# A change to a kernel

A Trainium2 kernel in Tile. Each change is traced through the code before it is run; then its result is given, and at the end why.

## The inputs

From the reference program:

~~~python
D_MODEL = 1024
BATCH = 1
SEQ = 256
DEPTH = 2
CTX_LEN = 256
GRID_W = 64
N_MIXERS = 2
FFN_DIM = 2816
N_FOURIER_GROUPS = 4
FOURIER_GROUP_DIM = D_MODEL // N_FOURIER_GROUPS
RET_HEADS = 4
RET_QK_DIM = D_MODEL // RET_HEADS
RET_V_DIM = 2 * D_MODEL // RET_HEADS
RET_QK_TOTAL = RET_HEADS * RET_QK_DIM
RET_V_TOTAL = RET_HEADS * RET_V_DIM
RET_IN_DIM = 2 * RET_QK_TOTAL + 2 * RET_V_TOTAL
RET_CHUNK = 128
ROPE_BASE = 10000.0
N_MOD = 9
NORM_EPS = 1e-6
N_FOURIER_LAYERS = (DEPTH + N_MIXERS - 1) // N_MIXERS
N_RET_LAYERS = DEPTH // N_MIXERS
D_FF = 2816
HG_DK = 128
HG_HEADS = D_MODEL // HG_DK
HG_DV = D_MODEL // HG_HEADS
HG_WK = HG_HEADS * HG_DK
HG_WV = HG_HEADS * HG_DV
HG_CHUNK = 64
ATT_PATTERNS = ((128, 1), (512, 4), (2048, 16))
ATT_GROUPS = 3
ATT_HEADS = 4
ATT_DH = 128
ATT_W = ATT_GROUPS * ATT_HEADS * ATT_DH
ATT_OUT = ATT_HEADS * ATT_DH
ROPE_THETA = 10000.0
EPS = 1e-6
P_IN = sum(SPLIT_SIZES)
_drawn_inputs = setup_inputs
def setup_inputs(seed=0):
    out = dict(first_inputs(seed))
    for name, value in second_inputs(seed + 1).items():
        if name != "x":
            out[name + "_2"] = value
    return out
def setup_inputs(seed=0):
    import zlib
    import numpy as np
    out = dict(_drawn_inputs(seed))
    spreads = {}
    factors = {'ada_b': 2.926,
     'norm_g': 4.055,
     'four_b': 8.0,
     'hgrn_lb_logits_2': 3.436,
     'attn_q_norm_2': 8.0,
     'attn_k_norm_2': 8.0}
    for name, (base, spread) in spreads.items():
        noise = np.random.default_rng([zlib.crc32(name.encode()), seed]).standard_normal(out[name].shape)
        drawn = base * np.exp(spread * noise) if base else spread * noise
        out[name] = __import__('jax').numpy.asarray(drawn.astype(out[name].dtype))
    for name, factor in factors.items():
        out[name] = (out[name] * factor).astype(out[name].dtype)
    return out
~~~

## The kernel

This version passes the check below. Parts that the changes do not touch are left out, as marked.

~~~python
import numpy as np
from collections import deque
from contextlib import ExitStack
import concourse.bass as bass
import concourse.tile as tile
from concourse import mybir
from concourse._compat import with_exitstack
F32 = mybir.dt.float32
F32R = mybir.dt.float32r
I32 = mybir.dt.int32
U8 = mybir.dt.uint8
AF = mybir.ActivationFunctionType
OP = mybir.AluOpType
# ... lines 14 to 16 left out
KT = 8
N1 = 512
N2 = 256
FF = 2816
FT = FF // 128
EPS = 1e-6
NRAW = 4
NSLOT = 44
NMM = 6
VEC = [("c", 8), ("c_ctx", 8), ("ada_b", 144), ("norm_g", 48), ("final_g", 8), ("four_b", 8),
# ... lines 27 to 34 left out
def const_tables():
# ... lines 36 to 49 left out
    row = np.repeat(np.arange(4, dtype=f), 64)
    col = np.tile(np.arange(64, dtype=f), 4)
    a = np.concatenate([row[:, None] * inv, col[:, None] * inv], axis=1).astype(f)
# ... lines 53 to 74 left out
class Ker:
    def __init__(self, tc, I, out, plan):
        self.tc, self.nc, self.I, self.out = tc, tc.nc, I, out
        self.V, self.A, self.T = self.nc.vector, self.nc.scalar, self.nc.tensor
        self.free = deque(range(NSLOT))
        self.where = {}
        self.peak = 0
        self.plan = plan
        self.asked = []
        self.ndma = self.nspl = self.nget = 0
        self.wget, self.wsplit, self.hold = -1, 0, None
        self.rawt, self.splt = {}, {}
        self.bg = deque()
# ... lines 88 to 93 stand in the diff
        self.raw = ctx.enter_context(tc.tile_pool(name="raw", bufs=NRAW))
        self.wsp = ctx.enter_context(tc.tile_pool(name="wsp", bufs=3))
        self.tmpp = ctx.enter_context(tc.tile_pool(name="tmpp", bufs=4))
        self.ar = ctx.enter_context(tc.tile_pool(name="ar", bufs=1))
        self.stp = ctx.enter_context(tc.tile_pool(name="stp", bufs=2))
        self.psp = ctx.enter_context(tc.tile_pool(name="psp", bufs=NMM, space=PSUM))
        self.pax = ctx.enter_context(tc.tile_pool(name="pax", bufs=8 - NMM, space=PSUM))
    def alloc(self, shape, dt=F32):
        i = self.free.popleft()
# ... lines 103 to 107 left out
    def rel(self, *ts):
        for t in ts:
            i, _ = self.where.pop(id(t))
            self.free.append(i)
    def tmp(self, shape, dt=F32):
        return self.tmpp.tile(shape, dt, name="tmp", tag="tmp")
# ... lines 114 to 117 left out
    def _dma(self, i):
        src, raw = self.plan[i]
        t = self.raw.tile([128, 2048], F32, name="raw", tag="raw")
        n = src.shape[1] * src.shape[2]
        v = t[:, :n].rearrange("p (k c) -> p k c", k=src.shape[1])
        self.nc.sync.dma_start(v, src)
        self.rawt[i] = (t, v, n)
    def _split(self, i):
        src, raw = self.plan[i]
        if raw:
# ... lines 128 to 131 left out
        self.A.activation(wh[:, :n], t[:, :n], AF.Copy)
        self.V.tensor_sub(wl[:, :n], t[:, :n], wh[:, :n].bitcast(F32))
        k = src.shape[1]
# ... lines 135 to 147 left out
    def get(self, src, raw=False):
        self.asked.append((src, raw))
        i = self.nget
        self.nget += 1
        if self.plan is None:
            return (self.nc, self.nc) if not raw else self.nc
        assert self.plan[i] == (src, raw) or str(self.plan[i]) == str((src, raw))
        if not raw:
            self.wget += 1
        self.pump()
        if raw:
            return self.rawt.pop(i)[1]
        return self.splt.pop(i)
    def getw(self, w, k0, k1, c0, c1):
        return self.get(w.rearrange("(k p) m -> p k m", p=128)[:, k0:k1, c0:c1])
    def tick(self):
        if self.urgent:
            f = self.urgent.popleft()
# ... lines 166 to 177 stand in the diff
        while self.pend:
            self.pend.popleft()()
    def mm3(self, ps, ah, al, bh, bl, first, last):
        T = self.T
        T.matmul(ps, ah, bh, start=first, stop=False)
        T.matmul(ps, ah, bl, start=False, stop=False)
        T.matmul(ps, al, bh, start=False, stop=last)
    def split_to(self, h, l, src):
        self.A.activation(h, src, AF.Copy)
# ... lines 187 to 197 stand in the diff
            V.scalar_tensor_tensor(y, a, 1.5, y, OP.add, OP.mult)
        return y
class Split:
    def __init__(self, K, nt, n):
        self.K, self.n, self.per = K, n, 512 // n
        self.hs, self.ls = [], []
        self.grow(nt)
    def grow(self, nt):
        K, n = self.K, self.n
        cnt = -(-nt // self.per)
        self.hs += [K.alloc([128, self.per, n], F32R) for _ in range(cnt)]
        self.ls += [K.alloc([128, self.per, n], F32R) for _ in range(cnt)]
    def h(self, k, a=0, b=None):
        return self.hs[k // self.per][:, k % self.per, a:b or self.n]
    def l(self, k, a=0, b=None):
        return self.ls[k // self.per][:, k % self.per, a:b or self.n]
    def rel(self):
        self.K.rel(*[t for t in self.hs + self.ls if t is not None])
# ... lines 216 to 218 left out
class Many:
    def __init__(self, K, nt, n, dt=F32):
        self.K, self.n, self.per = K, n, 512 // n
        cnt = -(-nt // self.per)
        self.ts = [K.alloc([128, self.per, n], dt) for _ in range(cnt)]
    def __call__(self, k, a=0, b=None):
        return self.ts[k // self.per][:, k % self.per, a:b or self.n]
    def rel(self):
        self.K.rel(*self.ts)
# ... lines 228 to 235 left out
LAT, CTX = slice(0, 256), slice(256, 512)
STREAM = (LAT, CTX)
class Model(Ker):
    def consts(self):
        nc, V = self.nc, self.V
        self.vec = self.cst.tile([128, NVEC], F32, name="vec")
        nc.scalar.dma_start(self.vec, self.I["vecs"])
        self.ident = self.cst.tile([128, 128], F32, name="ident")
        nc.scalar.dma_start(self.ident, self.I["ident"])
        self.x = self.cst.tile([128, KT, N1], F32, name="x")
        self.ada_begin()
        xv = self.I["xT"].rearrange("(k p) t -> p k t", p=128)
        nc.scalar.dma_start(self.x[:, :, LAT], xv[:, :, LAT])
# ... lines 249 to 253 left out
        self.rb = self.cst.tile([128, N2], F32, name="rb")
        self.sqs = self.cst.tile([128, N1], F32, name="sqs")
        self.mod = self.cst.tile([128, 72, 2], F32, name="mod")
        self.ca = self.cst.tile([128, 24, 2], F32, name="ca")
# ... lines 258 to 263 left out
    def v(self, name, off=0, n=8):
        return self.vec[:, VOFF[name] + off:VOFF[name] + off + n]
    def ada_first(self, ch):
        V, A, T = self.V, self.A, self.T
        w = self.I["ada_n"].rearrange("(k p) m -> p k m", p=128)
        pa = self.aux([128, 256])
        for k in range(0, KT, 2):
            r = self.get(w[:, k:k + 2, ch * D:(ch + 1) * D], raw=True)
# ... lines 272 to 276 left out
        sb = self.tmp([128, 256])
        A.activation(sb, pa, AF.Copy)
# ... lines 279 to 281 left out
        bias = self.v("ada_b", 8 * ch).rearrange("p (j i) -> p i j", i=2)
        m = self.mod[:, 8 * ch:8 * ch + 8, :].rearrange("p (j i) s -> p i j s", i=2)
        for s in range(2):
            src = pt.rearrange("p i (j q) -> p i j q", j=4)[:, :, :, s]
            V.tensor_tensor(m[:, :, :, s], src, bias, OP.add)
        self.ada_use(0, ch)
    def ada_use(self, l, ch):
        V = self.V
        g = ch // 3
        if ch % 3 == 1:
            ng = self.v("norm_g", 24 * l + 8 * g)
            for s in range(2):
                V.scalar_tensor_tensor(self.ca[:, 8 * g:8 * g + 8, s], self.mod[:, 8 * ch:8 * ch + 8, s],
                                       1.0, ng, OP.add, OP.mult)
        if ch in (2, 8):
            V.tensor_scalar(self.cm[:, (ch // 8) * 8:(ch // 8) * 8 + 8, :],
                            self.mod[:, 8 * ch:8 * ch + 8, :], 0.5, None, OP.mult)
    def ada_begin(self):
        self.cb = []
        for n in ("c", "c_ctx"):
            t = [self.alloc([128, 512]) for _ in range(2)]
            src = self.I[n + "_row"]
            for i in range(2):
                self.nc.scalar.dma_start(t[i], bass.AP(tensor=src.tensor, offset=src.offset + 512 * i,
                                                       ap=[[0, 128], [1, 512]])
                                         if self.plan is not None else None)
            self.cb.append(t)
        self.bg.append(lambda: [self.A.activation(t, t, AF.Silu) for tt in self.cb for t in tt])
    def ada_steps(self, l, ch):
# ... lines 311 to 340 stand in the diff
            q = sqs
        else:
            q = self.tmp([128, c.stop - c.start])
        if scale is None:
            self.A.activation(q, src, AF.Square)
# ... lines 346 to 353 stand in the diff
                          start=True, stop=True)
        return pc
    def rstd(self, c):
        return self.rsqrt(self.mean_sq(self.sqs[:, c]), 2)
    def bcast(self, pb, r, n):
# ... lines 359 to 365 stand in the diff
        def one():
            st["r"] = self.rstd(c)
        def tiles(d0, d1):
            def f():
                if d0 == 0:
# ... lines 371 to 388 stand in the diff
            e = slice(128 * m, 128 * m + 128)
            self.mm3(ps, wh[:, k - k0, e], wl[:, k - k0, e], X.h(k - j0, c.start, c.stop),
                     X.l(k - j0, c.start, c.stop), first and k == k0, last and k == k1 - 1)
    def gemm_n(self, ps, u, X, tt, k0=0, k1=KT):
        wh, wl = u
        for k in range(k0, k1):
# ... lines 395 to 401 stand in the diff
            G = Gs[f0] = Split(self, f1 - f0, N1)
            for f in range(f0, f1, 2):
                ug = self.getw(wg, 0, KT, 128 * f, 128 * f + 256)
                pg = [self.mm() for _ in range(2)]
                if f == 0:
                    self.hold = self.wget
                    uu = self.getw(wu, 0, KT, 128 * f, 128 * f + 256)
                    pu = [self.mm() for _ in range(2)]
                    for c in STREAM:
                        for u, p in ((ug, pg), (uu, pu)):
                            for m in range(2):
                                self.gemm_t(p[m][:, c], u, H, m, c, 0, KT, True, True)
# ... lines 414 to 416 left out
                    for m in range(2):
                        self.ffn_act(G, m, pg[m], pu[m], N1)
                    continue
                for m in range(2):
                    self.gemm_t(pg[m], ug, H, m, both, 0, KT, True, True)
                    self.tick()
                uu = self.getw(wu, 0, KT, 128 * f, 128 * f + 256)
                for m in range(2):
                    pu = self.mm()
                    self.gemm_t(pu, uu, H, m, both, 0, KT, True, True)
                    self.ffn_act(G, f - f0 + m, pg[m], pu, N1)
                    self.tick()
            self.flush()
        def down(f0, f1):
            G = Gs[f0]
            ks = ((f0, f0 + 5), (f0 + 5, f1)) if f1 - f0 > 8 else ((f0, f1),)
            for mp in range(4):
                pd = [self.mm() for _ in range(2)]
                for k0, k1 in ks:
                    u = self.getw(wd, k0, k1, 256 * mp, 256 * mp + 256)
                    for m in range(2):
                        self.gemm_t(pd[m], u, G, m, both, k0, k1, k0 == f0, k1 == f1, f0)
                        if k1 == f1:
                            self.resid(2 * mp + m, pd[m], gate, both)
                        self.tick()
            G.rel()
        up(0, 10)
        down(0, 10)
# ... lines 445 to 452 stand in the diff
        for s in range(2):
            e = slice(max(c.start, STREAM[s].start), min(c.stop, STREAM[s].stop))
# ... lines 455 to 479 stand in the diff
        n = N2 + 2 if shift else N2
        cx, c = slice(0, n), slice(0, N2)
        for hi, (f0, f1) in enumerate(self.HALVES):
            G = Split(self, f1 - f0, N2)
            for f in range(f0, f1, 2):
                ug = self.getw(wg, 0, KT, 128 * f, 128 * f + 256)
                pg = [self.mm([128, n]) for _ in range(2)]
                for m in range(2):
                    self.gemm_t(pg[m], ug, X, m, cx, 0, KT, True, True)
                    self.tick()
                uu = self.getw(wu, 0, KT, 128 * f, 128 * f + 256)
                for m in range(2):
                    pu = self.mm([128, n])
                    self.gemm_t(pu, uu, X, m, cx, 0, KT, True, True)
                    self.ffn_act(G, f - f0 + m, pg[m], pu, N2, self.rb, shift)
# ... lines 495 to 497 left out
            self.flush()
            km = (f0 + f1) // 2
            for mp in range(4):
                pd = [self.mm([128, N2]) for _ in range(2)]
                for k0, k1 in ((f0, km), (km, f1)):
                    u = self.getw(wd, k0, k1, 256 * mp, 256 * mp + 256)
                    for m in range(2):
                        self.gemm_t(pd[m], u, G, m, c, k0, k1, k0 == f0, k1 == f1, f0)
# ... lines 506 to 510 left out
            G.rel()
    def ffn_act(self, G, f, pg, pu, n, rb=None, shift=False):
        V, A = self.V, self.A
        sg = self.tmp([128, n])
        g = self.tmp([128, n])
# ... lines 516 to 518 left out
        elif shift:
            b = self.stp.tile([128, 2], F32, name="sh", tag="sh", bufs=4)
# ... lines 521 to 523 left out
            A.activation(sg, sg, AF.Silu, bias=b[:, 0:1])
            V.tensor_mul(g, pu[:, :n], rb)
            V.scalar_tensor_tensor(g, g, b[:, 1:2], sg, OP.add, OP.mult)
# ... lines 527 to 531 left out
        A.activation(G.h(f), g, AF.Copy)
        self.flush()
        self.defer(lambda: V.tensor_sub(G.l(f), g, G.h(f).bitcast(F32)))
    def resid_half(self, d, ps):
        self.V.scalar_tensor_tensor(self.x[:, d, LAT], ps, 0.5, self.x[:, d, LAT], OP.mult, OP.add)
    def dft_load(self):
        nc = self.nc
        r1 = [self.alloc([128, 512]) for _ in range(2)]
        r2 = self.alloc([128, 2, 256])
        for i in range(2):
            nc.scalar.dma_start(r1[i], self.I["dft1"][:, i])
        nc.scalar.dma_start(r2, self.I["dft2"])
        h = [self.alloc([128, 512], F32R) for _ in range(2)]
        l = [self.alloc([128, 512], F32R) for _ in range(2)]
        h2, l2 = self.alloc([128, 2, 256], F32R), self.alloc([128, 2, 256], F32R)
        for i in range(2):
            self.split_to(h[i], l[i], r1[i])
        self.split_to(h2, l2, r2)
        self.rel(*r1, r2)
        self.dft = (h, l, h2, l2)
    def fourier(self, H, g_next):
        V, A, T = self.V, self.A, self.T
        th, tl, sh, sl = self.dft
        Ys = [Split(self, 0, N2) for _ in range(2)]
        steps = [(g, s) for s in range(2) for g in range(4)]
        UV = {}
        def one(g, s):
            uh = [self.alloc([128, 512], F32R) for _ in range(2)]
            ul = [self.alloc([128, 512], F32R) for _ in range(2)]
            for tt in range(2):
                ps = self.mm()
                for dt in range(2):
                    k, c = 2 * g + dt, 256 * s + 128 * tt
                    self.mm3(ps, H.h(k, c, c + 128), H.l(k, c, c + 128), th[dt], tl[dt], dt == 0, dt == 1)
# ... lines 566 to 568 left out
            if s == 1:
                H.rel_k(2 * g)
                H.rel_k(2 * g + 1)
# ... lines 572 to 578 left out
                    c = slice(128 * mt, 128 * mt + 128)
                    e = slice(256 + 128 * mt, 384 + 128 * mt)
                    self.mm3(ps, uh[nt][:, c], ul[nt][:, c], th[nt][:, :256], tl[nt][:, :256], nt == 0, False)
                    self.mm3(ps, uh[nt][:, e], ul[nt][:, e], sh[:, nt], sl[:, nt], False, nt == 1)
                k = 2 * g + mt
                self.split_to(Y.h(k), Y.l(k), ps)
                self.tick()
            self.rel(*uh, *ul)
# ... lines 587 to 592 stand in the diff
        two(*steps[-1])
        h, l, h2, l2 = self.dft
        self.rel(*h, *l, h2, l2)
        w = self.I["four_w"][0]
        gate = lambda d, s: self.mod[:, 40 + d, s:s + 1]
        for i in range(2):
            u = self.getw(w, 0, 4, 512 * i, 512 * i + 512)
            for m in range(4):
                ps = self.mm()
                for s, c in enumerate(STREAM):
                    self.gemm_t(ps[:, c], u, Ys[s], m, LAT, 0, 4, True, True)
                self.resid(4 * i + m, ps, gate, slice(0, N1))
                self.tick()
        def evac(d, ps, c):
            s = c.start // 256
            t = self.tmp([128, 256])
            V.tensor_scalar(t, ps, self.v("four_b", d, 1), gate(d, s), OP.add, OP.mult)
# ... lines 610 to 613 left out
        H = self.by_stream(Shift, 4, w, None, g_next, evac)
        for Y in Ys:
            Y.rel()
        return H
    def ret_prep(self):
        nc, V = self.nc, self.V
        self.rr = [self.alloc([128, 2, 256]) for _ in range(2)]
        for i in range(2):
            nc.scalar.dma_start(self.rr[i], self.I["rrope"][:, 2 * i:2 * i + 2])
        self.dist = self.alloc([128, 2, 256])
        nc.scalar.dma_start(self.dist, self.I["dist"])
        src = self.I["ret_decay"]
        t = self.cst.tile([128, 4, 8], F32, name="dec")
        nc.scalar.dma_start(t[:, 0], bass.AP(tensor=src.tensor, offset=src.offset, ap=[[0, 128], [1, 8]])
                            if self.plan is not None else None)
        V.tensor_scalar(t[:, 1], t[:, 0], -1.0, None, OP.mult)
        V.tensor_tensor(t[:, 2], t[:, 0], t[:, 1], OP.max)
        V.tensor_scalar(t[:, 1], t[:, 2], -1.0, None, OP.mult)
        V.tensor_scalar(t[:, 3], t[:, 2], -256.0, None, OP.mult)
        self.dec = t
    def ret_mask(self, hd):
        V, A = self.V, self.A
# ... lines 636 to 639 left out
        t = self.tmp([128, 2, 256])
        V.tensor_scalar(ml, self.dist, 0.0, nd[:, f], OP.max, OP.mult)
        V.tensor_scalar(t, self.dist, 0.0, pd[:, b], OP.min, OP.mult)
# ... lines 643 to 647 left out
        A.activation(mc, self.dist, AF.Exp, bias=nd256[:, f], scale=nd[:, f])
        t2 = self.tmp([128, 2, 256])
        A.activation(t2, self.dist, AF.Exp, bias=nd256[:, b], scale=pd[:, b])
        V.tensor_add(mc, mc, t2)
        return ml, mc
    def rope(self, dst, ps, ct, st):
        V = self.V
        a, b = self.tmp([128, 2, 256]), self.tmp([128, 2, 256])
# ... lines 656 to 661 left out
    def retention(self, H, after):
        V, A, T = self.V, self.A, self.T
        wi, wo = self.I["ret_w_in"][0], self.I["ret_w_out"][0]
        gate = lambda d, s: self.mod[:, 40 + d, s:s + 1]
        def out_proj(hd, O, last):
            for mp in range(2):
                u = self.getw(wo, 4 * hd, 4 * hd + 4, 512 * mp, 512 * mp + 512)
                for m in range(4):
                    ps = self.mm([128, 256])
                    self.gemm_t(ps, u, O, m, LAT, 0, 4, True, True)
                    self.resid(4 * mp + m, ps, gate, LAT)
# ... lines 673 to 677 left out
        for hd in range(4):
# ... lines 679 to 681 left out
            for m in range(2):
                self.gemm_t(pq[m], uq, H, m, LAT, 0, KT, True, True)
# ... lines 684 to 690 left out
            for q in range(2):
# ... lines 692 to 694 left out
                for m in range(2):
                    ps = self.mm([128, 256])
                    self.gemm_t(ps, ug, H, m, LAT, 0, KT, True, True)
# ... lines 698 to 702 left out
            for m in range(2):
                self.gemm_t(pk[m], uk, H, m, slice(0, N1), 0, KT, True, True)
# ... lines 705 to 708 left out
            for m in range(2):
                A.activation(c32[:, m], pk[m][:, 256:], AF.Copy, scale=1.0 / 16)
# ... lines 711 to 715 left out
            def v_unit(q):
# ... lines 717 to 720 left out
                for tt in range(4):
                    ps = self.mm([128, 256])
                    self.gemm_n(ps, uv, H, tt)
# ... lines 724 to 726 left out
            def y_unit(v):
                vh, vl = v
                y = self.alloc([128, 2, 256])
                for e in range(2):
# ... lines 731 to 736 left out
                    A.activation(y[:, e], ps, AF.Copy)
# ... lines 738 to 742 left out
            for s in range(2):
                for jt in range(2):
# ... lines 745 to 748 left out
                    t = self.tmp([128, 256])
# ... lines 750 to 756 left out
            else:
# ... lines 758 to 760 left out
                H.rel()
# ... lines 762 to 769 left out
    def gnorm(self, yr, sg):
        V, A, T = self.V, self.A, self.T
        O = Split(self, 4, 256)
        st = {}
        def s1():
            sm = self.tmp([128, 256])
# ... lines 776 to 779 left out
        def means(src):
            pc = self.aux([128, 2])
            for i in range(2):
                T.matmul(pc[:, i:i + 1], src[:, 128 * i:128 * i + 128], self.oD[:, 1:2], start=True, stop=True)
            return pc
        def s2():
            mu = self.stp.tile([128, 2], F32, name="mu", tag="mu", bufs=2)
            V.tensor_copy(mu, means(st["sm"]))
            st["mu"] = mu
        def s3():
            pb = self.aux([128, 256])
            self.bcast(pb, st["mu"], 256)
            sq = [self.tmp([128, 2, 256]) for _ in range(2)]
            for i in range(4):
                y = yr[i // 2][:, i % 2]
                V.tensor_sub(y, y, pb)
# ... lines 796 to 803 left out
        def s5():
            pb = self.aux([128, 256])
            self.bcast(pb, st["r"], 256)
            for i in range(4):
                y = yr[i // 2][:, i % 2]
                V.tensor_mul(y, y, pb)
# ... lines 810 to 812 left out
        self.urgent.extend([s2, None, s3, None, None, s4, None, s5])
        return O
    def shifted_begin(self, g):
        self.X = Split(self, KT, N2 + 2)
        self.Xg = lambda d: self.ca[:, 8 * g + d, 0:1]
        for d in range(KT):
            b = self.mod[:, 24 * g + d, 0:1].to_broadcast([128, 2])
            self.A.activation(self.X.h(d, N2), b, AF.Copy)
            self.V.tensor_sub(self.X.l(d, N2), b, self.X.h(d, N2).bitcast(F32))
    def final_begin(self):
        V = self.V
        self.X = Split(self, KT, N2)
        self.fg = self.cst.tile([128, 8], F32, name="fg")
        V.tensor_mul(self.fg, self.v("final_g"), self.v("ffn1_norm_2"))
        self.Xg = lambda d: self.fg[:, d:d + 1]
# ... lines 828 to 835 stand in the diff
            pc = self.mean_sq(self.sqs[:, LAT])
            p2 = self.mean_sq(self.sq2)
            st["r1"] = r1 = self.rsqrt(pc, 2)
            t = self.stp.tile([128, 2, 2], F32, name="fr", tag="fr", bufs=1)
            V.tensor_mul(t[:, 0], r1, r1)
            V.tensor_mul(t[:, 0], t[:, 0], p2)
            r2 = self.rsqrt(t[:, 0], 2)
            self.rt = t[:, 1]
            V.tensor_mul(self.rt, r1, r2)
            self.rel(self.sq2)
        def two():
            pb = self.aux([128, N2])
            self.bcast(pb, self.rt, N2)
            self.A.activation(self.rb, pb, AF.Copy)
        def three():
            pb = self.aux([128, N2])
            self.bcast(pb, st["r1"], N2)
            for d in range(KT):
                V.scalar_tensor_tensor(self.x[:, d, LAT], self.x[:, d, LAT], self.v("final_g", d, 1), pb,
                                       OP.mult, OP.mult)
        self.urgent.extend([one, two, three])
        return self.X
    def pre_begin(self, name, l):
        self.X = Split(self, KT, N2)
        self.Xg = lambda d: self.v(name, 8 * l + d, 1)
    def pre(self, d):
# ... lines 862 to 870 stand in the diff
            pb = self.aux([128, N2])
            self.bcast(pb, self.rt, N2)
            self.A.activation(self.rb, pb, AF.Copy)
        self.urgent.extend([one, two])
        return self.X
    def b2_consts(self):
        nc, V, A = self.nc, self.V, self.A
        self.arope = self.x[:, 6:8, 256:].rearrange("p c (t d) -> p c t d", t=2)
        nc.scalar.dma_start(self.arope, self.I["arope"])
        self.amask = self.cst.tile([128, 2, 3, 128], F32, name="amask")
        nc.scalar.dma_start(self.amask, self.I["amask"])
# ... lines 882 to 884 left out
        for i in range(2):
            nc.scalar.dma_start(t[i], self.I["hmask"][:, 3 * i:3 * i + 3])
# ... lines 887 to 904 left out
        V.tensor_scalar(self.olb, self.lb, -1.0, 1.0, OP.mult, OP.add)
    COLS = dict(hq=0, hf=1024, hi=2048, hg=3072, aq=4096, ak=5632, av=7168, ga=8704, gb=9728)
    MIX = (("H", 0), ("H", 1), ("A", 0), ("H", 2), ("H", 3), ("A", 1), ("G", 0))
    def unit_t(self, X, n, off):
# ... lines 909 to 911 left out
        for m in range(2):
            self.gemm_t(ps[:, m], u, X, m, LAT, 0, KT, True, True)
# ... lines 914 to 923 left out
    def by_r(self, dst, ps):
        self.V.tensor_tensor(dst, ps, self.rb[:, None, :].to_broadcast([128, 2, 256]), OP.mult)
    def mixer(self, l, X):
        V, A, T, I = self.V, self.A, self.T, self.I
        self.w_in = I["w_in_2"][l]
        self.oa = Split(self, 0, N2)
        self.ob = Split(self, 0, N2)
        gq = [self.alloc([128, 3, 128]) for _ in range(2)]
        for i, n in enumerate(("attn_q_norm_2", "attn_k_norm_2")):
            src = self.I[n][l]
            self.nc.scalar.dma_start(gq[i].rearrange("p g d -> p (g d)"),
                                     bass.AP(tensor=src.tensor, offset=src.offset, ap=[[0, 128], [1, 384]])
                                     if self.plan is not None else None)
        self.gq = gq
        for kind, p in self.MIX:
            if kind == "H":
# ... lines 940 to 942 left out
            else:
                self.rel(*gq)
                sg = [Many(self, KT, N2) for _ in range(2)]
# ... lines 946 to 952 left out
        while self.bg:
            self.tick()
        for mp in range(4):
            u = self.getw(I["w_branch_a_2"][l], 0, KT, 256 * mp, 256 * mp + 256)
            ps = self.mm([128, 2, 256])
            for m in range(2):
                self.gemm_t(ps[:, m], u, self.oa, m, LAT, 0, KT, True, True)
            V.tensor_mul(sg[0].ts[mp], sg[0].ts[mp], ps)
        Mg = Split(self, KT, N2)
        for mq in range(2):
            u = self.getw(I["w_branch_b_2"][l], 0, 4, 512 * mq, 512 * mq + 512)
            for h in range(2):
                ps = self.mm([128, 2, 256])
                for m in range(2):
                    self.gemm_t(ps[:, m], u, self.ob, 2 * h + m, LAT, 0, 4, True, True)
# ... lines 968 to 976 left out
        for mp in range(4):
            u = self.getw(I["w_out_2"][l], 0, KT, 256 * mp, 256 * mp + 256)
            for m in range(2):
                ps = self.mm([128, 256])
                self.gemm_t(ps, u, Mg, m, LAT, 0, KT, True, True)
                d = 2 * mp + m
                V.tensor_add(self.x[:, d, :N2], ps, self.x[:, d, :N2])
# ... lines 984 to 986 left out
    def hgrn_in(self, l, p, X):
        V, A = self.V, self.A
        L, S, k, q, v, gt = [self.alloc([128, 2, 256]) for _ in range(6)]
        ps = self.unit_t(X, "hf", 256 * p)
        z = self.tmp([128, 2, 256])
        self.by_r(z, ps)
        A.activation(z, z, AF.Sigmoid)
        for m in range(2):
            d = 2 * p + m
            V.tensor_scalar(z[:, m], z[:, m], self.olb[:, l, d:d + 1], self.lb[:, l, d:d + 1], OP.mult, OP.add)
        V.tensor_scalar(k, z, -1.0, 1.0, OP.mult, OP.add)
# ... lines 998 to 1000 left out
        s = self.tmp([128, 2, 256])
# ... lines 1002 to 1006 left out
        for tt in range(2):
            A.activation(v[:, tt], ps[:, tt], AF.Copy, scale=self.rt[:, tt:tt + 1])
# ... lines 1009 to 1016 left out
    def hgrn_steps(self, p, L, S, k, q, v, gt):
        V, A, T = self.V, self.A, self.T
        LEV = (1, 2, 4, 8, 16, 32, 64, 128)
        st = {}
# ... lines 1021 to 1095 left out
        def out3():
            pb = self.aux([128, 512])
# ... lines 1098 to 1114 left out
    def attn_in(self, l, p, X):
        V, A = self.V, self.A
# ... lines 1117 to 1119 left out
        for kind in range(2):
            for g in range(3):
# ... lines 1122 to 1130 left out
                for tt in range(2):
                    for hd in range(2):
                        jk = self.tmpp.tile([128, 128], F32, name="jk", tag="jk", bufs=2)
# ... lines 1134 to 1152 left out
    def attn_steps(self, p, ss, QR, vv):
        V, A, T = self.V, self.A, self.T
        st = {}
        QT = {}
        def norm():
            rt = self.rt
            w = self.stp.tile([128, 3, 2], F32, name="aw", tag="aw")
            V.tensor_mul(w[:, 0], rt, rt)
            V.tensor_scalar(w[:, 0], w[:, 0], 1.0 / 128, None, OP.mult)
            s4 = ss.rearrange("p k g t h -> p (k g) t h")
            V.tensor_tensor(s4, s4, w[:, 0, None, :, None].to_broadcast([128, 6, 2, 2]), OP.mult)
            y = self.rsqrt(ss.rearrange("p k g t h -> p (k g t h)"), 24)
            y4 = y.rearrange("p (k t h) -> p k t h", k=6, t=2)
            V.tensor_tensor(s4, y4, rt[:, None, :, None].to_broadcast([128, 6, 2, 2]), OP.mult)
            V.tensor_scalar(s4[:, :3], s4[:, :3], 128.0 ** -0.5, None, OP.mult)
        def diag(kind, g):
            def f():
                qr = QR[kind, g]
                V.tensor_tensor(qr, qr, ss[:, kind, g, :, :, None].to_broadcast([128, 2, 2, 128]), OP.mult)
            return f
        def turn(kind, g):
            def f():
                qr = QR.pop((kind, g))
                pt = self.mm([128, 2, 2, 128])
                for hd in range(2):
                    for tt in range(2):
                        T.transpose(pt[:, hd, tt], qr[:, tt, hd], self.ident)
                self.rel(qr)
                t = self.alloc([128, 2, 256])
                A.activation(t, pt.rearrange("p h t q -> p h (t q)"), AF.Copy)
                QT[kind, g] = t
            return f
        BL = ((0, 0, 1), (1, 0, 0), (1, 1, 1))
        def scores(hd):
            def f():
                sm = [self.alloc([128, 3, 128]) for _ in range(3)]
                mx = self.stp.tile([128, 8], F32, name="mx", tag="mx")
                for i, (tb, sb, mk) in enumerate(BL):
                    ps = self.mm([128, 3, 128])
                    for g in range(3):
                        T.matmul(ps[:, g], QT[0, g][:, hd, 128 * tb:128 * tb + 128],
                                 QT[1, g][:, hd, 128 * sb:128 * sb + 128], start=True, stop=True)
                    V.tensor_tensor_reduce(sm[i].rearrange("p g s -> p (g s)"), ps.rearrange("p g s -> p (g s)"),
                                           self.amask[:, mk].rearrange("p g s -> p (g s)"), 1.0, -3e38,
                                           OP.add, OP.max, mx[:, i:i + 1])
                V.tensor_tensor(mx[:, 1:2], mx[:, 1:2], mx[:, 2:3], OP.max)
                V.tensor_scalar(mx[:, 0:2], mx[:, 0:2], -1.0, None, OP.mult)
                st["sm", hd], st["mx", hd] = sm, mx
            return f
        def soft(hd):
            def f():
                sm, mx = st["sm", hd], st["mx", hd]
                for i in range(3):
                    w = sm[i].rearrange("p g s -> p (g s)")
                    tb = min(i, 1)
                    A.activation(w, w, AF.Exp, bias=mx[:, tb:tb + 1], accum_out=mx[:, 3 + i:4 + i])
                V.tensor_add(mx[:, 4:5], mx[:, 4:5], mx[:, 5:6])
                V.reciprocal(mx[:, 6:8], mx[:, 3:5])
                for i in range(3):
                    V.tensor_scalar(sm[i], sm[i], mx[:, 6 + min(i, 1):7 + min(i, 1)], None, OP.mult)
                if hd == 1:
                    self.rel(*QT.values())
            return f
        def turnp(hd):
            def f():
                sm = st.pop(("sm", hd))
                pt = []
                for i, (tb, sb, mk) in enumerate(BL):
                    ps = self.mm([128, 3, 128])
                    for g in range(3):
                        T.transpose(ps[:, g], sm[i][:, g], self.ident)
                    t = self.alloc([128, 3, 128])
                    A.activation(t, ps, AF.Copy)
                    pt.append(t)
                self.rel(*sm)
                st["pt", hd] = pt
            return f
        def outs(hd):
            def f():
                if hd == 0:
                    st["po"] = self.aux([128, 2, 256])
                po, pt = st["po"], st.pop(("pt", hd))
                c = slice(128 * hd, 128 * hd + 128)
                for g in range(3):
                    T.matmul(po[:, hd, :128], vv[g][:, 0, c], pt[0][:, g], start=g == 0, stop=g == 2)
                for g in range(3):
                    for i in (1, 2):
                        T.matmul(po[:, hd, 128:], vv[g][:, i - 1, c], pt[i][:, g],
                                 start=(g == 0 and i == 1), stop=(g == 2 and i == 2))
                self.rel(*pt)
                if hd == 1:
                    self.ob.grow(2)
                    self.split_to(self.ob.hs[p], self.ob.ls[p], po)
                    self.rel(*vv)
# ... lines 1247 to 1254 left out
def small_inputs(inp):
# ... lines 1256 to 1261 left out
    return {"vecs": np.ascontiguousarray(vecs), "xT": np.ascontiguousarray(xT),
# ... lines 1263 to 1265 left out
            "ada_t": np.ascontiguousarray(aw.transpose(0, 2, 1)).reshape(2 * 9 * D, D)}
# ... lines 1267 to 1279 left out
def body(M, stop):
    I, out = M.I, M.out
# ... lines 1282 to 1284 left out
    def w(l, j):
        return I["ffn_w_gate"][l, j], I["ffn_w_up"][l, j], I["ffn_w_down"][l, j]
    M.consts()
    for s in range(2):
        for d in range(KT):
            M.stat(d, STREAM[s])
    H = Split(M, KT, N1)
    steps = M.norm_steps(0, 0, H)
    M.ada_first(0)
    steps[0]()
    M.ada_first(1)
    M.urgent.extend(steps[1:])
    M.drain_urgent()
    M.urgent.extend(M.norm_steps(0, 1, H, gap=1, per=4))
# ... lines 1299 to 1308 stand in the diff
    for l, ch in ((0, 8), (1, 0), (1, 1), (1, 2), (1, 3)):
        M.bg.extend(M.ada_steps(l, ch))
    H = M.ffn2s(H, *w(0, 1), half[1], 0)
    if upto == 2:
# ... lines 1313 to 1325 stand in the diff
            M.shifted = True
            M.shifted_begin(2)
        M.pre(d)
    M.retention(H, after)
    X = M.pre_end()
    if upto == 4:
        return dump()
    M.b2_consts()
    M.final_begin()
    def resid(d, ps):
        M.resid(d, ps, half[1], LAT)
# ... lines 1337 to 1344 left out
    for l in range(2):
        M.pre_begin("mix_norm_2", l)
        def ww(j):
            wi = I[f"ffn{j}_w_in_2"][l]
            return wi[:, :FF], wi[:, FF:], I[f"ffn{j}_w_out_2"][l]
# ... lines 1350 to 1359 left out
        else:
            M.ffn(X, *ww(2), M.resid_half, lambda d: M.nc.sync.dma_start(ov[:, d], M.x[:, d, :N2]))
@with_exitstack
def program(ctx, tc, I, out, stop=None):
    M = Model(Dummy(), I, out, None)
    M.cst = M.raw = M.wsp = M.tmpp = M.ar = M.stp = M.psp = M.pax = Dummy()
    body(M, stop)
    plan = M.asked
    M = Model(tc, I, out, plan)
# ... lines 1369 to 1374 left out
def kernel(**inputs):
# ... lines 1376 to 1379 left out
    I = {n: nc.dram_tensor("in_" + n, a.shape, mybir.dt.from_np(a.dtype), kind="ExternalInput").ap()
         for n, a in arrays.items()}
    out = nc.dram_tensor("out_xT", (D, N2), F32, kind="ExternalOutput").ap()
    with tile.TileContext(nc) as tc:
        program(tc, I, out)
    r = run_bass_kernel_spmd(nc, [{"in_" + n: a for n, a in arrays.items()}], core_ids=[0])
    return np.ascontiguousarray(r.results[0]["out_xT"].T)[None]
~~~

## The check

Each version is built for the chip and then run in the instruction-level simulator with its race detector on. The run must end, and the outputs must be finite and agree with the reference within bounds. A version can fail by a data race, a semaphore race, a deadlock, NaN or inf, wrong values, a read of memory that it has not written, or a refusal by the build. The simulator fills memory that was never written with NaN and refuses most reads of bytes that still belong to an earlier tile. Tile gives a tile its slot at its first write; tiles of one tag take their slots in the order in which the code first writes them, while other ready work may be reordered; a deadlock over slots is found when the kernel is built.

## Change 1, to the kernel above

~~~diff
--- before.py
+++ after.py
@@ -88,6 +88,7 @@
         self.urgent = deque()
         self.pend = deque()
         self.uid = 0
+        self.quiet = False
     def pools(self, ctx):
         tc = self.tc
         self.cst = ctx.enter_context(tc.tile_pool(name="cst", bufs=1))
@@ -166,12 +167,14 @@
             if f:
                 f()
         elif self.bg:
-            f = self.bg.popleft()
-            if f:
-                f()
+            if not self.quiet:
+                f = self.bg.popleft()
+                if f:
+                    f()
     def drain_urgent(self):
         while self.urgent:
             self.tick()
+        self.quiet = False
     def defer(self, fn):
         self.pend.append(fn)
     def flush(self):
@@ -187,11 +190,11 @@
         self.V.tensor_sub(l, src, h.bitcast(F32))
     def rsqrt(self, ms, n):
         V = self.V
-        t = self.tmpp.tile([128, 4, n], F32, name="nw", tag="nw", bufs=3)
-        w, h, y, a = t[:, 0], t[:, 1], t[:, 2], t[:, 3]
-        V.tensor_scalar(w, ms, EPS, None, OP.add)
-        V.tensor_scalar(y.bitcast(I32), w.bitcast(I32), -0.5, 1597463007.0, OP.mult, OP.add)
-        V.tensor_scalar(h, w, -0.5, None, OP.mult)
+        t = self.tmpp.tile([128, 3, n], F32, name="nw", tag="nw", bufs=3)
+        h, y, a = t[:, 0], t[:, 1], t[:, 2]
+        V.tensor_scalar(h, ms, EPS, -0.5, OP.add, OP.mult)
+        V.tensor_scalar(y.bitcast(I32), h.bitcast(I32), -0.5, float(0x5f3759df - 2 ** 30 - 2 ** 22), OP.mult,
+                        OP.add)
         for _ in range(3):
             V.tensor_mul(a, y, y)
             V.tensor_mul(a, a, h)
@@ -311,30 +314,29 @@
         V = self.V
         ns = 2 if (l == 0 or ch < 5) else 1
         st = {}
-        def part(q):
+        def part(q, j):
             def f():
-                row = 9216 * l + 1024 * ch + 256 * q
-                src = self.I["ada_t"][row:row + 256].rearrange("(j p) k -> p j k", p=128)
-                r = self.get(src, raw=True)
-                if q == 0:
-                    st["a"] = self.stp.tile([128, 8, 2, 2], F32, name="ada", tag="ada", bufs=2)
-                a = st["a"]
-                for j in range(2):
-                    for s in range(ns):
-                        for i in range(2):
-                            jk = self.tmpp.tile([128, 512], mybir.dt.bfloat16, name="jb", tag="jb", bufs=1)
-                            V.scalar_tensor_tensor(jk, r[:, j, 512 * i:512 * i + 512], 1.0, self.cb[s][i],
-                                                   OP.mult, OP.mult,
-                                                   accum_out=a[:, 2 * q + j, s, i:i + 1])
-                if q == 3:
+                if j == 0:
+                    row = 9216 * l + 1024 * ch + 256 * q
+                    src = self.I["ada_t"][row:row + 256].rearrange("(j p) k -> p j k", p=128)
+                    st["r"] = self.get(src, raw=True)
+                    if q == 0:
+                        st["a"] = self.stp.tile([128, 8, 2, 2], F32, name="ada", tag="ada", bufs=2)
+                r, a = st["r"], st["a"]
+                for s in range(ns):
+                    for i in range(2):
+                        jk = self.tmpp.tile([128, 512], mybir.dt.bfloat16, name="jb", tag="jb", bufs=1)
+                        V.scalar_tensor_tensor(jk, r[:, j, 512 * i:512 * i + 512], 1.0, self.cb[s][i],
+                                               OP.mult, OP.mult, accum_out=a[:, 2 * q + j, s, i:i + 1])
+                if q == 3 and j == 1:
                     for s in range(ns):
                         m = self.mod[:, 8 * ch:8 * ch + 8, s]
                         V.tensor_add(m, a[:, :, s, 0], a[:, :, s, 1])
                         V.tensor_add(m, m, self.v("ada_b", 72 * l + 8 * ch))
                     self.ada_use(l, ch)
             return f
-        return [f for q in range(4) for f in (part(q), None, None)]
-    def stat(self, d, c, sqs=None, scale=None):
+        return [f for q in range(4) for f in (part(q, 0), part(q, 1)) + ((None,) if q % 2 else ())]
+    def stat(self, d, c, sqs=None, scale=None, keep=False):
         src = self.x[:, d, c]
         sqs = self.sqs[:, c] if sqs is None else sqs
         if d == 0:
@@ -346,8 +348,11 @@
         else:
             self.A.activation(q, src, AF.Square, scale=scale)
         if d:
-            self.V.tensor_add(sqs, sqs, q)
+            if not keep:
+                self.flush()
+            self.defer(lambda: self.V.tensor_add(sqs, sqs, q))
     def mean_sq(self, sqs):
+        self.flush()
         pc = self.aux([128, 2])
         for i in range(2):
             self.T.matmul(pc[:, i:i + 1], sqs[:, 128 * i:128 * i + 128], self.oD[:, 0:1],
@@ -359,7 +364,7 @@
         for i in range(n // 128):
             self.T.transpose(pb[:, 128 * i:128 * i + 128], r[:, i:i + 1].to_broadcast([128, 128]),
                              self.ident)
-    def norm_steps(self, g, s, H, gap=2, per=2):
+    def norm_steps(self, g, s, H, wait=0, gap=2, per=2, xa=None):
         V, A = self.V, self.A
         c = STREAM[s]
         st = {}
@@ -371,18 +376,29 @@
                     st["pb"] = self.aux([128, 256])
                     self.bcast(st["pb"], st["r"], 256)
                 for d in range(d0, d1):
+                    sc, b = self.ca[:, 8 * g + d, s:s + 1], self.mod[:, 24 * g + d, s:s + 1]
+                    h, l = H.h(d, c.start, c.stop), H.l(d, c.start, c.stop)
+                    if xa:
+                        t = xa(d)
+                        V.tensor_mul(t, t, st["pb"])
+                        A.activation(h, t, AF.Identity, bias=b)
+                        self.flush()
+                        self.defer(lambda t=t, h=h, l=l, b=b: V.scalar_tensor_tensor(
+                            l, t, b, h.bitcast(F32), OP.add, OP.subtract))
+                        continue
                     t = self.tmp([128, 256])
                     V.tensor_mul(t, self.x[:, d, c], st["pb"])
-                    sc, b = self.ca[:, 8 * g + d, s:s + 1], self.mod[:, 24 * g + d, s:s + 1]
-                    h, l = H.h(d, c.start, c.stop), H.l(d, c.start, c.stop)
                     A.activation(h, t, AF.Identity, scale=sc, bias=b)
-                    V.tensor_scalar(t, t, sc, b, OP.mult, OP.add)
+                    f = self.tmp([128, 256])
+                    V.tensor_scalar(f, t, sc, b, OP.mult, OP.add)
                     self.flush()
-                    self.defer(lambda t=t, h=h, l=l: V.tensor_sub(l, t, h.bitcast(F32)))
+                    self.defer(lambda f=f, h=h, l=l: V.tensor_sub(l, f, h.bitcast(F32)))
                 if d1 == KT:
                     self.flush()
+                    if xa:
+                        xa.rel()
             return f
-        return [one] + [None] * (gap - 1) + [tiles(d, d + per) for d in range(0, KT, per)]
+        return [None] * wait + [one] + [None] * (gap - 1) + [tiles(d, d + per) for d in range(0, KT, per)]
     def gemm_t(self, ps, u, X, m, c, k0, k1, first, last, j0=0):
         wh, wl = u
         for k in range(k0, k1):
@@ -395,7 +411,7 @@
             c0 = 128 * tt
             self.mm3(ps, X.h(k, c0, c0 + 128), X.l(k, c0, c0 + 128), wh[:, k - k0], wl[:, k - k0],
                      k == k0, k == k1 - 1)
-    def ffn2s(self, H, wg, wu, wd, gate, g_next):
+    def ffn2s(self, H, wg, wu, wd, gate, g_next, mid=None, late=(1, 1, 4)):
         both = slice(0, N1)
         Gs = {}
         def up(f0, f1):
@@ -445,8 +461,10 @@
         up(10, 18)
         up(18, 22)
         H.rel()
+        if mid:
+            mid()
         down(10, 18)
-        H = self.by_stream(Gs[18], 18, wd, gate, g_next)
+        H = self.by_stream(Gs[18], 18, wd, gate, g_next, None, late)
         Gs[18].rel()
         return H
     def resid(self, d, ps, gate, c):
@@ -455,25 +473,29 @@
             if e.start < e.stop:
                 self.V.scalar_tensor_tensor(self.x[:, d, e], ps[:, e.start - c.start:e.stop - c.start],
                                             gate(d, s), self.x[:, d, e], OP.mult, OP.add)
-    def by_stream(self, G, f0, w, gate, g_next, evac=None):
+    def by_stream(self, G, f0, w, gate, g_next, evac=None, late=(1, 1, 4)):
         us = [self.getw(w, f0, f0 + 4, 0, 512)]
         self.hold = self.wget
         us.append(self.getw(w, f0, f0 + 4, 512, 1024))
         H = None
+        self.quiet = True
         for s, c in enumerate(STREAM):
+            xa = Many(self, KT, N2)
             for d in range(KT):
                 ps = self.mm([128, 256])
                 self.gemm_t(ps, us[d // 4], G, d % 4, c, f0, f0 + 4, True, True, f0)
                 (evac or (lambda d, ps, c: self.resid(d, ps, gate, c)))(d, ps, c)
                 self.stat(d, c)
+                self.A.activation(xa(d), self.x[:, d, c], AF.Copy, scale=self.ca[:, 8 * g_next + d, s:s + 1])
                 self.tick()
                 if s == 1 and d == 3:
                     self.hold = None
             if s == 0:
                 H = Split(self, KT, N1)
-                self.urgent.extend(self.norm_steps(g_next, 0, H, gap=3))
+                self.urgent.extend(self.norm_steps(g_next, 0, H, 2, 2, xa=xa))
         self.drain_urgent()
-        self.urgent.extend(self.norm_steps(g_next, 1, H, gap=1, per=4))
+        self.quiet = True
+        self.urgent.extend(self.norm_steps(g_next, 1, H, *late, xa=xa))
         return H
     HALVES = ((0, 12), (12, 22))
     def ffn(self, X, wg, wu, wd, resid, after=None, shift=False):
@@ -587,6 +609,7 @@
         for i, (g, s) in enumerate(steps):
             if s == 1 and g == 0:
                 self.drain_urgent()
+                self.quiet = True
             one(g, s)
             if i:
                 two(*steps[i - 1])
@@ -828,8 +851,9 @@
         self.sq2 = self.alloc([128, N2])
     def final_pre(self, d):
         self.pre(d)
-        self.stat(d, LAT, self.sq2, self.v("final_g", d, 1))
+        self.stat(d, LAT, self.sq2, self.v("final_g", d, 1), keep=True)
     def final_end(self):
+        self.flush()
         V = self.V
         st = {}
         def one():
@@ -862,9 +886,11 @@
         x, g = self.x[:, d, LAT], self.Xg(d)
         h, l = self.X.h(d, 0, N2), self.X.l(d, 0, N2)
         self.A.activation(h, x, AF.Copy, scale=g)
-        self.V.scalar_tensor_tensor(l, x, g, h.bitcast(F32), OP.mult, OP.subtract)
-        self.stat(d, LAT)
+        self.flush()
+        self.defer(lambda: self.V.scalar_tensor_tensor(l, x, g, h.bitcast(F32), OP.mult, OP.subtract))
+        self.stat(d, LAT, keep=True)
     def pre_end(self):
+        self.flush()
         def one():
             self.rt = self.rstd(LAT)
         def two():
@@ -1299,10 +1325,9 @@
     half = [lambda d, s, j=j: M.cm[:, 8 * j + d, s:s + 1] for j in range(2)]
     for ch in range(2, 8):
         M.bg.extend(M.ada_steps(0, ch))
-    H = M.ffn2s(H, *w(0, 0), half[0], 1)
+    H = M.ffn2s(H, *w(0, 0), half[0], 1, M.dft_load, (5, 2, 2))
     if upto == 0:
         return dump()
-    M.dft_load()
     H = M.fourier(H, 2)
     if upto == 1:
         return dump()
@@ -1313,13 +1338,12 @@
         return dump()
     for ch in range(4, 9):
         M.bg.extend(M.ada_steps(1, ch))
-    H = M.ffn2s(H, *w(1, 0), half[0], 1)
+    H = M.ffn2s(H, *w(1, 0), half[0], 1, M.ret_prep, (2, 1, 4))
     while M.bg:
         M.tick()
     M.rel(*M.cb[0], *M.cb[1])
     if upto == 3:
         return dump()
-    M.ret_prep()
     M.shifted = False
     def after(d):
         if not M.shifted:
~~~

### Trace

1. The diff, in order.
   - `quiet` flag: gates `bg` in `tick`, and is cleared by `drain_urgent`.
   - `rsqrt`: the `nw` tile goes from 4 to 3 rows, with a new seed constant.
   - `ada_steps`: each `part` becomes two, and the raw tile is kept in `st["r"]`.
   - `stat`: the add into `sqs` is deferred, and `mean_sq` flushes.
   - `norm_steps`: `wait` and `xa` arguments, plus a second `tmp` called `f`.
   - `ffn2s`: `mid` and `late`.
   - `by_stream`: `xa = Many(KT, N2)` per stream (4 arena slots), an ACT copy into it, and quiet settings.
   - `fourier`: sets quiet.
   - `pre`, `final_pre`, `pre_end`, `final_end`: deferrals and flushes.
   - `body`: `dft_load` and `ret_prep` become `mid` calls.

2. `rsqrt`. `h = (ms + EPS) * -0.5`, so the bits of h as a signed integer are bits(w) - 2^23 - 2^31. Times -0.5 this gives -bits(w)/2 + 2^22 + 2^30. The new constant subtracts exactly 2^30 and 2^22 from 0x5f3759df, so the sum is the old seed. Rounding of the integer in the FP32 ALU costs about a hundred units in the last place, which three Newton rounds absorb. The loop reads h as -w/2, as before. `w` has no remaining reader in the printed lines. At n=24 the tile only shrinks.

3. Can `quiet` strand `bg`? `by_stream` ends with `self.quiet = True`, and `while M.bg: M.tick()` after the third `ffn2s` would spin for ever if `bg` still held work.
   - A new `ada_steps` list has 4·2 + 2 = 10 entries.
   - Ticks in `ffn2s` after f=0: `up(0,10)` gives 4·4 = 16, `down(0,10)` 4·2·2 = 16, `up(10,18)` 16, `up(18,22)` 8, `down(10,18)` 8. The sum is 64.
   - First call: 6·10 = 60, plus perhaps the Silu entry, is 61. Second and third calls: 50 each.
   - All are at most 64, so `bg` is empty before each `by_stream`.

   This needs quiet cleared in the f=0 branch. The lines after its gemms are left out. They must finish the CTX half of H before the CTX gemm, and a drain there would clear the flag, but it is not visible. The same holds for `retention`, before the mixer's `while self.bg`.

4. Are modulations ready where read? In the first call ch 2 takes entries 1 to 11, within the 16 ticks before `down(0,10)` reads `cm`. The new ACT copy reads `ca[:, 8*g_next + d]`. For g=1 that needs ch 4, done by entry 31. `fourier`'s g=2 needs ch 7, done by 61. In the second call (0,8) is done by 10 and (1,1) by 30. In the third (1,4) is done by 10, with ns=2 since 4 < 5, so column s=1 is written too. Every read follows its writer.

5. Does the raw tile, now held over a tick, deadlock? `raw` has 4 slots. A `getw` may fall between `part(q,0)` and `part(q,1)`, and its pump may emit a DMA that takes the held slot, perhaps a split behind it. That DMA waits for the release, which needs the VectorE ops of `part(q,1)`. Those need only `r`, `cb`, `a` and the `jb` slot, whose previous users are `part(q,0)` ops. None needs the data of the later DMA or split, so likely no cycle forms, unless a split that waits for that DMA stands ahead of them on VectorE. The pump body itself is left out. `bg` runs out before quiet, so no half part is left over.

6. Arena count, limit 44.
   - First call at `mid`: Gs[10] 16, Gs[18] 8, `cb` 4, `dft_load` peak 9 = 37. Then `by_stream`: 8 + 4 + 6 + xa 8 + H 16 = 42.
   - Fourier start: H 16, xa 4, dft 6, cb 4 = 30. At i=3: 30 + 4 held u slots + Y 4 = 38, `one` makes 42. The 11th tick, in that `one`, then frees xa, and Y growth makes 40.
   - Fourier's `by_stream`: Ys 16, cb 4, xa 8, H 16 = 44.
   - Next `up(0,10)`: H 16, xa 4, cb 4, G 20 = 44.
   - Third call: `up(0,10)` again 44. `mid` is 16 + 8 + 4 + 3 = 31, and `by_stream` 8 + 4 + 3 + 8 + 16 = 39.

   Does the first xa go in time? Its steps are 2 + 1 + 1 + 4 = 8, and the s=1 loop has 8 ticks. Nothing exceeds 44. Retention starts at 16 + 4 + 3 = 23 with `cb` gone. Its exact peak is hidden, but xa goes after 5 ticks.

7. `xa` arithmetic. `xa = x*ca`, then times `pb`, then h = t + b by Identity, and `l = (t + b) - h`. The same value as before up to rounding. `[P,1]` scale and bias in SBUF are legal, and Copy with a pointer scale is already used in `pre`. The write of `xa(d)` follows the residual into x. `tensor_mul` reads one PSUM operand only.

8. Does a deferred op outlive its tile? The last tile step calls `self.flush()` before `xa.rel()`. The lambda binds t, h, l, b by default arguments, so the loop does not rebind them. In `stat`, `q` and `sqs` are locals of the call. The d=7 add for LAT is still pending while s=1, d=0 writes the CTX columns, which are disjoint, and d=1 flushes it. `mean_sq` flushes before its matmul, so every sum is complete. `self.rel(self.sq2)` comes after both `mean_sq` calls.

9. `tmp`, 4 buffers. In the path without xa the live ones are pending f, new t and new f: 3. In `final_pre` two q tiles stay pending until the next `pre` flushes. In `final_pre` the pending `l` of `pre` reads x[d], which is changed next by `three`, after `final_end`'s `self.flush()`. `pre_end` also flushes before X is used.

10. The `mid` moves. `dft_load` writes `self.dft` before `fourier` reads it, and its raw tiles are released after `split_to` emitted their reads. `ret_prep` writes `rr`, `dist`, `dec` before `retention`. Neither calls `get`, so the plan keeps its order. PSUM: `pb` is the only aux tile held across tile steps, as `bg` ada parts take none.

11. Weighing. The riskiest new accesses are the xa slots, which bring the arena to exactly 44 and are freed at `xa.rel()` after the flush, and the quiet flag at `while M.bg`, closed by 61 or 50 entries against 64 ticks. What remains is a hidden missing drain, which would hang. The forecast is a pass.

Verdict before the run: it passes the check (chance of passing: 84 in 100).

### Result

The version passed the check.

## Why change 1 passed

A near version read memory that it had not written, or went out of bounds:

~~~text
RuntimeError: Attempt to read data for sbuf tensor s10_448_13154 (id: 1759) accessed memory that's potentially conflicting with
  - s10_295_9790 (line 105, id: 1442)
~~~

From that version to this one:

~~~diff
--- before.py
+++ after.py
@@ -854,4 +854,5 @@
         self.stat(d, LAT, self.sq2, self.v("final_g", d, 1), keep=True)
     def final_end(self):
+        self.flush()
         V = self.V
         st = {}
@@ -890,4 +891,5 @@
         self.stat(d, LAT, keep=True)
     def pre_end(self):
+        self.flush()
         def one():
             self.rt = self.rstd(LAT)
~~~

The easiest place to break is the end of the prefetching norm. `pre` now defers the write of the low part, `self.defer(lambda: self.V.scalar_tensor_tensor(l, x, g, ...))`, and each `pre` flushes only the previous d. After d = 7 that write is still in `pend`. The next consumer is a GEMM such as `self.gemm_t(pg[m], ug, X, m, cx, 0, KT, True, True)`, whose first call reads `X.l(7)` before any tick can run `one`, whose `mean_sq` would flush. The added `self.flush()` at the top of `pre_end` and `final_end` emits the write before X is returned.

The near version differs only in lacking those two lines. Its message reports a read of tile `s10_448_13154` touching bytes that still belong to `s10_295_9790`. That fits an X low tile in a reused arena slot. The first `pre_end` in program order, after `retention`, returns the X of `shifted_begin`, with n = N2 + 2 = 258 and `per` = 1: `X.l(7)` then has its own tile, of which only the two columns from N2 on are written. For the later X with n = N2 = 256, `per` is 2, so one tile holds d = 6 and 7: the d = 6 half is written, while the d = 7 half is not. The message does not say which X it was; program order points to the first. The deciding rule, no read of bytes that still belong to an earlier tile, comes from the message and the stated check; the missing write comes from the code.

On a chip. No chip run of this version is shown, and a pass in the simulator leaves that open.

The trace in hindsight. The forecast was right. Step 9 covers the near version's fault with "`pre_end` also flushes before X is used" and the matching `final_end` line, though step 11 ranks the arena and the quiet flag as riskier. The recount gives: 16 + 16 + 16 + 8 + 8 = 64 ticks against 61 or 50 entries; slots 37, 42, 42, 44, 44, 44, 31, 39; first-xa steps 2 + 1 + 1 + 4 = 8. Step 3 rested on left-out lines of the f = 0 branch and `retention`, step 5 on the left-out pump body, and step 6 left retention's peak open. The pass settles these for the checker: no hang, no slot shortage. It does not show how the hidden lines do it.

To carry over. When a change defers a write by one loop trip, check that the last trip's write is flushed before the finished buffer reaches its reader, not only in a step queued for later.
